# A change to a kernel

A Trainium2 kernel in raw Bass for eight cores. Each change is traced through the code before it is run; then its result is given, and at the end why.

## The inputs

From the reference program:

~~~python
D_MODEL = 1024
BATCH = 8
SEQ = 4096
DEPTH = 1
HEAD_DIM = 64
DIL_PAIRS = ((128, 1), (512, 4), (2048, 16))
DIL_HEADS_PER_GROUP = 4
DIL_HEADS = DIL_HEADS_PER_GROUP * len(DIL_PAIRS)
DIL_WIDTH = DIL_HEADS * HEAD_DIM
DIL_OUT = DIL_HEADS_PER_GROUP * HEAD_DIM
DIL_QBLOCK = 64
NA_HEADS = 8
NA_WIDTH = NA_HEADS * HEAD_DIM
GRID_W = 64
NA_KH_MAX = 8
NA_KW = 16
NA_QC = 16
NA_KC = NA_QC + NA_KW
N_EXPERTS = 16
EC_CAPACITY_FACTOR = 2
EXPERT_FF = 1024
ROPE_THETA = 10000.0
EPS = 1e-6
SPLIT_SIZES = (DIL_WIDTH, DIL_WIDTH, DIL_WIDTH, NA_WIDTH, NA_WIDTH, NA_WIDTH, D_MODEL, D_MODEL)
IN_COLS = sum(SPLIT_SIZES)
SPLIT_POINTS = tuple(sum(SPLIT_SIZES[:i + 1]) for i in range(len(SPLIT_SIZES) - 1))
def setup_inputs(seed: int = 0) -> dict:
    key = jax.random.key(seed)
    ks = jax.random.split(key, 16)
    f32 = jnp.float32
    def nrm(k, shape, scale):
        return jax.random.normal(k, shape, f32) * scale
    def gain(k, shape):
        return 1.0 + 0.05 * jax.random.normal(k, shape, f32)
    L = DEPTH
    return {
        'x': nrm(ks[0], (BATCH, SEQ, D_MODEL), 1.0),
        'norm1_g': gain(ks[1], (L, D_MODEL)),
        'w_in': nrm(ks[2], (L, D_MODEL, IN_COLS), D_MODEL ** -0.5),
        'dil_q_norm_g': gain(ks[3], (L, HEAD_DIM)),
        'dil_k_norm_g': gain(ks[4], (L, HEAD_DIM)),
        'na_q_norm_g': gain(ks[5], (L, HEAD_DIM)),
        'na_k_norm_g': gain(ks[6], (L, HEAD_DIM)),
        'na_rpb': nrm(ks[7], (L, NA_HEADS, 2 * NA_KH_MAX - 1, 2 * NA_KW - 1), 0.1),
        'w_dil_branch': nrm(ks[8], (L, DIL_OUT, D_MODEL), DIL_OUT ** -0.5),
        'w_na_branch': nrm(ks[9], (L, NA_WIDTH, D_MODEL), NA_WIDTH ** -0.5),
        'w_out': nrm(ks[10], (L, D_MODEL, D_MODEL), D_MODEL ** -0.5),
        'norm2_g': gain(ks[11], (L, D_MODEL)),
        'w_router': nrm(ks[12], (L, D_MODEL, N_EXPERTS), D_MODEL ** -0.5),
        'w_gate': nrm(ks[13], (L, N_EXPERTS, D_MODEL, EXPERT_FF), D_MODEL ** -0.5),
        'w_up': nrm(ks[14], (L, N_EXPERTS, D_MODEL, EXPERT_FF), D_MODEL ** -0.5),
        'w_down': nrm(ks[15], (L, N_EXPERTS, EXPERT_FF, D_MODEL), EXPERT_FF ** -0.5),
    }
~~~

## The kernel

This version passes the check below. Parts that the changes do not touch are left out, as marked.

~~~python
import itertools
import numpy as np
from contextlib import ExitStack
import concourse.bass as bass
import concourse.mybir as mybir
from concourse.bass_utils import run_bass_kernel_spmd
F32 = mybir.dt.float32
BF16 = mybir.dt.bfloat16
I32 = mybir.dt.int32
U32 = mybir.dt.uint32
AF = mybir.ActivationFunctionType
ALU = mybir.AluOpType
AX = mybir.AxisListType
S = 4096
D = 1024
# ... lines 16 to 31 left out
NA_ECOLS = _o
C_IDENT, C_BONES, C_RMAT, C_ONES, C_TRIU = 0, 128, 256, 384, 512
# ... lines 34 to 41 left out
def host_consts():
# ... lines 43 to 56 left out
    q2 = np.arange(512)[None, :] % 256
# ... lines 58 to 73 left out
    cosT = np.tile(cos, (4, 1))
    sinT = np.tile(sin, (4, 1))
    negm = np.zeros((128, NA_ECOLS), np.float32)
# ... lines 77 to 100 left out
CW = 256
PRE = [1, 2, 3, 4, 6, 7, 9, 10, 12, 14]
def build_program():
    nc = bass.Bass("TRN2", target_bir_lowering=False)
    def din(name, shape, dt=F32):
        return nc.dram_tensor(name, list(shape), dt, kind="ExternalInput").ap()
    def dscr(name, shape, dt):
        return nc.dram_tensor(name, list(shape), dt, kind="Internal").ap()
# ... lines 109 to 112 left out
    g2_d = din("g2rep", [128, D])
# ... lines 114 to 116 left out
    negm_d = din("negm", [128, NA_ECOLS])
# ... lines 118 to 120 left out
    wo_d = din("w_out", [D, D])
    wr_d = din("w_router", [D, 32])
# ... lines 123 to 125 left out
    out_d = nc.dram_tensor("out", [S, D], F32, kind="ExternalOutput").ap()
    qkT_d = dscr("qkT", [2560, S], BF16)
    sgT_d = dscr("sgT", [2048, S], BF16)
    v_d = dscr("vtok", [S, 1280], BF16)
    h2_d = dscr("h2", [S, D], BF16)
    wcv_d = dscr("wcv", [len(PRE), 3, 128, 8, D], BF16)
    uid = [0]
    def sbuf(es, name, shape, dtype):
        uid[0] += 1
        return es.enter_context(nc.sbuf_tensor("sb%d_%s" % (uid[0], name), list(shape), dtype))
    def psum(es, name, shape, dtype):
        uid[0] += 1
        return es.enter_context(nc.psum_tensor("ps%d_%s" % (uid[0], name), list(shape), dtype))
    def sring(es, name, n, shape, dtype):
        return [sbuf(es, "%s%d" % (name, i), shape, dtype) for i in range(n)]
# ... lines 141 to 146 stand in the diff
            return [sem("%s%d" % (name, i)) for i in range(n)]
        cst = sbuf(es, "cst", [128, C_TOTAL], F32)
        cstb = sbuf(es, "cstb", [128, C_IOTA], BF16)
        g1 = sbuf(es, "g1", [128, 8], F32)
# ... lines 151 to 154 left out
        ident_b = cstb[:, C_IDENT:C_IDENT + 128]
# ... lines 156 to 171 left out
            e.dma_start(out=wcv_d[n, m, :, c, :], in_=(wg_d, wu_d, wd_d)[m][PRE[n], c * 128:(c + 1) * 128, :]).then_inc(cv_st, 16)
        N_CONV = 24 * len(PRE)
        conv_at = iter(range(N_CONV))
        def convert_next(e, n):
# ... lines 176 to 206 stand in the diff
        a_ln = sem("a_ln")
        a_rr = sem("a_rr")
        a_xn = sem("a_xn")
        a_tr = sem("a_tr")
        a_ht = sem("a_ht")
        cs_ld = sem("cs_ld")
        w_ld = sems("w_ld", 4)
        b_mm = sem("b_mm")
        b_vact = sem("b_vact")
        b_vdve = sem("b_vdve")
        b_sig = sem("b_sig")
        b_sq = sem("b_sq")
        b_ms = sem("b_ms")
        b_ln = sem("b_ln")
        b_rstd = sem("b_rstd")
        b_nrm = sem("b_nrm")
        b_rot = sem("b_rot")
        b_t1 = sem("b_t1")
        b_t2 = sem("b_t2")
        b_add = sem("b_add")
        stg_st = sems("stg_st", NSTG)
        vst_st = sems("vst_st", NVST)
        chunks = []
        for (nm, c0, wd) in W_SEGS:
# ... lines 231 to 233 left out
        for tb in range(8):
# ... lines 235 to 237 left out
        NB1 = len(itemsB)
        for ci, (nm, col0, off) in enumerate(chunks):
# ... lines 240 to 249 left out
        NB = len(itemsB)
        first_of = {}
        chunk_end = {}
        for (n, ci, kd, a, b) in itemsB:
            first_of.setdefault(ci, n)
            chunk_end[ci] = n + 1
        nv_act, nv_dve, ng, nq, nd, nst, nvs, npair = {}, {}, {}, {}, {}, {}, {}, {}
        c_va = c_vd = c_g = c_q = c_d = c_vs = c_pair = 0
        c_st = [0] * NSTG
        for (n, ci, kd, a, b) in itemsB:
            if kd == 'v':
                if a % 2 == 0:
                    c_va += 1
                else:
                    c_vd += 1
                if a % 4 == 3:
                    c_vs += 1
            if kd == 'g':
                c_g += 1
            if kd in 'nd':
                c_q += 1
            if kd == 'd':
                c_d += 1
            if kd != 'v':
                npair[n] = c_pair
                if b % 2 == 0:
                    c_st[c_pair % NSTG] += 1
                nst[n] = c_st[c_pair % NSTG]
# ... lines 278 to 283 stand in the diff
            return vst[v_slot(n, j) % NVST][:, j % 4, :]
        def v_free(e, n, j):
            k = v_slot(n, j)
            if k > NVST:
                e.wait_ge(vst_st[k % NVST], 16 * ((k - 1) // NVST))
        def stage(n, tb):
            return stg[npair[n] % NSTG][:, (tb % 2) * 512:(tb % 2) * 512 + 512]
        def stg_free(e, n, tb):
            if tb % 2 == 0 and nst[n] > 1:
                e.wait_ge(stg_st[npair[n] % NSTG], 16 * (nst[n] - 1))
        def psA_free(e, n):
            _, ci, kd, a, b = itemsB[n]
            if kd == 'v' and a % 2 == 0:
                e.wait_ge(b_vact, nv_act[n])
            elif kd == 'v':
                e.wait_ge(b_vdve, nv_dve[n])
            elif kd == 'g':
                e.wait_ge(b_sig, ng[n])
            else:
                e.wait_ge(b_nrm, nq[n])
        def load_wchunk(e, ci):
            nm, col0, off = chunks[ci]
            if ci >= 4:
                e.wait_ge(b_mm, chunk_end[ci - 4])
            e.dma_start(out=wbf[ci % 4][:],
                        in_=win_d[:, col0:col0 + CW].rearrange("(c p) n -> p c n", p=128)).then_inc(w_ld[ci % 4], 16)
        def load_x(e, t):
            if t >= 6:
                e.wait_ge(a_xn, t - 5)
            e.dma_start(out=xt[t % 6][:], in_=x_d[t * 128:(t + 1) * 128, :]).then_inc(a_xld[t % 6], 16)
        def A_norm_act(e, t):
# ... lines 315 to 318 left out
            e.activation(out=junk[:], in_=xt[k][:], func=AF.Square, accum_out=ss[k][:]).then_inc(a_ss, 1)
# ... lines 320 to 322 left out
            e.activation(out=ll[k][:], in_=ss[k][:], func=AF.Ln, scale=1.0 / D, bias=EPS).then_inc(a_ln, 1)
# ... lines 324 to 326 left out
            e.activation(out=rr[k][:], in_=ll[k][:], func=AF.Exp, scale=-0.5).then_inc(a_rr, 1)
        def B_v_act(e, n, j):
            e.wait_ge(b_mm, n + 1)
            if j % 4 == 0:
                v_free(e, n, j)
            e.copy(out=v_stage(n, j), in_=psA[n % 4][:, 0:CW]).then_inc(b_vact, 1)
        def B_v_dve(e, n, j):
            e.wait_ge(b_mm, n + 1)
            if j % 4 == 1:
                v_free(e, n, j)
            e.tensor_copy(out=v_stage(n, j), in_=psA[n % 4][:, 0:CW]).then_inc(b_vdve, 1)
        def B_v_sp(e, n, j):
            nm, col0, off = chunks[itemsB[n][1]]
            vc = V_COL[nm] + off
            e.wait_ge(b_vact, nv_act[n])
            e.wait_ge(b_vdve, nv_dve[n])
            e.dma_start(out=v_d[(j - 3) * 128:(j + 1) * 128, vc:vc + CW].rearrange("(a p) c -> p a c", p=128),
                        in_=vst[nvs[n] % NVST][:]).then_inc(vst_st[nvs[n] % NVST], 16)
        def B_mm_pe(e, i):
# ... lines 346 to 360 left out
            ins.then_inc(b_mm, 1)
        def va_items(s):
            return range(3 * (s - 4), 3 * (s - 4) + 3) if s >= 4 else ()
        def AB_sp(e):
# ... lines 365 to 370 left out
            for s in range(NT + 4):
                if s + 6 < NT:
                    load_x(e, s + 6)
                if s == 20:
                    e.dma_start(out=cosT[:], in_=cos_d).then_inc(cs_ld, 16)
# ... lines 376 to 451 left out
        def B_act(e):
            for i in range(NB1, NB + 1):
                if i < NB:
# ... lines 455 to 459 left out
                    elif kd == 'g':
                        e.wait_ge(b_mm, n + 1)
                        stg_free(e, n, tb)
                        e.activation(out=stage(n, tb), in_=ps[:], func=AF.Sigmoid).then_inc(b_sig, 1)
                    else:
                        q = nq[n]
                        e.wait_ge(b_mm, n + 1)
                        if q > 3:
                            e.wait_ge(b_ms, q - 3)
                        e.activation(out=sqb[q % 3][:], in_=ps[:], func=AF.Square).then_inc(b_sq, 1)
                if NB1 <= i - 1 < NB:
                    n, ci, kd, j, tb = itemsB[i - 1]
                    if kd in 'nd':
# ... lines 473 to 476 left out
                        e.activation(out=lnb[q % 2][:], in_=msps[q % 2][:], func=AF.Ln, bias=EPS).then_inc(b_ln, 1)
                        e.wait_ge(b_ln, q)
                        if q > 2:
                            e.wait_ge(b_nrm, q - 2)
                        e.activation(out=rstd[q % 2][:], in_=lnb[q % 2][:], func=AF.Exp, scale=-0.5).then_inc(b_rstd, 1)
        def B_dve(e):
            e.wait_ge(cs_ld, 32)
            for i in range(NB1, NB + 3):
# ... lines 485 to 488 left out
                if NB1 <= i - 1 < NB:
                    n, ci, kd, j, tb = itemsB[i - 1]
                    if kd in 'nd':
# ... lines 492 to 497 left out
                        else:
                            if d > 4:
                                e.wait_ge(b_rot, d - 4)
                                e.wait_ge(b_t1, d - 4)
                            dst = qnb[d % 4][:]
                        if chunks[ci][0] == 'kn':
                            a_ = psA[n % 4][:].rearrange("p (a m j) -> p m a j", a=8, m=4)
                            r_ = rstd[q % 2][:].rearrange("p (a m j) -> p m a j", a=8, m=4)
                            for m in range(4):
                                ins = e.scalar_tensor_tensor(out=dst[:, m * 128:(m + 1) * 128].rearrange("p (a j) -> p a j", j=16),
                                                             in0=a_[:, m], scalar=gcol, in1=r_[:, m], op0=ALU.mult, op1=ALU.mult)
                            ins.then_inc(b_nrm, 1)
                        else:
                            e.scalar_tensor_tensor(out=dst, in0=psA[n % 4][:], scalar=gcol, in1=rstd[q % 2][:],
                                                   op0=ALU.mult, op1=ALU.mult).then_inc(b_nrm, 1)
                if NB1 <= i - 3 < NB:
                    n, ci, kd, j, tb = itemsB[i - 3]
                    if kd == 'd':
# ... lines 516 to 519 left out
                        e.tensor_tensor(out=t2[d % 2][:], in0=rotps[d % 2][:], in1=sinT[:, tb * 512:(tb + 1) * 512],
                                        op=ALU.mult).then_inc(b_t2, 1)
                        e.wait_ge(b_t2, d)
                        e.wait_ge(b_t1, d)
                        stg_free(e, n, tb)
                        e.tensor_tensor(out=stage(n, tb), in0=t1[d % 2][:], in1=t2[d % 2][:], op=ALU.add).then_inc(b_add, 1)
        def B_pool(e):
            e.wait_ge(cs_ld, 32)
            for i in range(NB1, NB + 3):
# ... lines 529 to 532 left out
                if NB1 <= i - 3 < NB:
                    n, ci, kd, j, tb = itemsB[i - 3]
                    if kd == 'd':
                        d = nd[n]
                        e.wait_ge(b_nrm, nq[n])
                        if d > 2:
                            e.wait_ge(b_add, d - 2)
                        e.tensor_tensor(out=t1[d % 2][:], in0=qnb[d % 4][:], in1=cosT[:, tb * 512:(tb + 1) * 512],
                                        op=ALU.mult).then_inc(b_t1, 1)
                    if n % 2 == 0:
                        e.wait_ge(b_mm, n + 1)
                        convert_next(e, 1)
        def B_sp(e):
            for i in range(NB1, NB + 3):
# ... lines 547 to 552 stand in the diff
                        e.wait_ge(b_sig, ng[n])
                        B_store(e, n, sgT_d, SG_ROW[nm] + off + j * 128, tb)
                if NB1 <= i - 1 < NB:
                    n, ci, kd, j, tb = itemsB[i - 1]
                    nm, col0, off = chunks[ci]
                    if kd == 'n' and tb % 2 == 1:
                        e.wait_ge(b_nrm, nq[n])
                        B_store(e, n, qkT_d, QK_ROW[nm] + off + j * 128, tb)
                if NB1 <= i - 3 < NB:
                    n, ci, kd, j, tb = itemsB[i - 3]
                    nm, col0, off = chunks[ci]
                    if kd == 'd' and tb % 2 == 1:
                        e.wait_ge(b_add, nd[n])
                        B_store(e, n, qkT_d, QK_ROW[nm] + off + j * 128, tb)
# ... lines 567 to 590 stand in the diff
        esC.close()
        ones64 = cstb[:, C_ONES:C_ONES + 64]
        qd_ld = sems("qd_ld", 2)
        vg_ld = sems("vg_ld", 2)
        c_s = sem("c_s")
        c_exp = sem("c_exp")
        c_win = sem("c_win")
        c_y = sem("c_y")
        c_d = sem("c_d")
        c_ln = sem("c_ln")
        c_rd = sem("c_rd")
        c_yT = sem("c_yT")
        pairs = [(g, hp) for g in range(3) for hp in range(2)]
        itemsC = [(pi, r, jj) for pi, (g, hp) in enumerate(pairs) for r in range(GD[g]) for jj in range(S // GD[g] // 256)]
        NC_ = len(itemsC)
        end_c = {pi: max(n for n in range(NC_) if itemsC[n][0] == pi) + 1 for pi in range(6)}
        NWIN = 8 * 6
# ... lines 608 to 611 left out
        def c_pieces(n):
# ... lines 613 to 615 left out
            for a in range(2):
                j = 2 * jj + a
                lo, seen, hi = max(0, 128 * j - 64), (128 * j + 64 if j else 0), min(L, 128 * j + 192)
                for f, t in ((lo, seen), (seen, hi)):
                    while f < t:
                        t1 = min(t, (f // 512 + 1) * 512)
# ... lines 622 to 630 left out
        def C_load_V(e, g):
            d = GD[g]
            nblk = S // d // 128
            for r in range(d):
                e.dma_start(out=Vg[g % 2][:, r * nblk:(r + 1) * nblk, :],
                            in_=v_d[:, g * 256:(g + 1) * 256].rearrange("(j p r) c -> r p j c", p=128, r=d)[r]).then_inc(vg_ld[g % 2], 16)
        def C_load_pair(e, pi):
            g, hp = pairs[pi]
            k_ = pi % 2
            row = (4 * g + 2 * hp) * 64
            if pi >= 2:
# ... lines 642 to 651 stand in the diff
            C_load_pair(e, 3)
            e.wait_ge(c_win, 16)
# ... lines 654 to 661 stand in the diff
                    pi, r, jj = itemsC[i]
                    g, hp = pairs[pi]
                    d = GD[g]
                    k_ = pi % 2
                    L = S // d
                    if i == 0 or itemsC[i - 1][0] != pi:
                        e.wait_ge(qd_ld[k_], 32 * (pi // 2 + 1))
                    if i >= 2:
                        e.wait_ge(c_exp, i - 1)
                    sp_ = sps[i % 2]
                    q3 = qD[k_][:].rearrange("p (u r) -> p r u", r=d)
                    k3 = kD[k_][:].rearrange("p (u r) -> p r u", r=d)
# ... lines 674 to 687 left out
                    ins.then_inc(c_s, 1)
                n = i - 1
                if n >= 0:
                    pi, r, jj = itemsC[n]
                    g, hp = pairs[pi]
# ... lines 693 to 695 left out
                    e.wait_ge(c_exp, n + 1)
                    for k, (a, f, w, win, o) in enumerate(c_pieces(n)):
                        first, last = c_first[win] == (n, k), c_last[win] == (n, k)
                        if first and win >= 2:
                            e.wait_ge(c_y, win - 1)
                            e.wait_ge(c_d, win - 1)
                        for bank, is_den in ((yo[win % 2], False), (do[win % 2], True)):
                            for s_ in range(2):
                                ps_ = slice(64 * s_, 64 * s_ + 64)
                                hc = (2 * hp + s_) * 64
                                lhsT = ones64 if is_den else Vg[g % 2][:, r * nblk + 2 * jj + a, hc:hc + 64]
                                ins = e.matmul(bank[ps_, o:o + w], lhsT=lhsT, rhs=pt[n % 3][:, s_, f:f + w], start=first, stop=last)
                        if last:
                            ins.then_inc(c_win, 1)
# ... lines 710 to 714 left out
            if g == 1:
                return buf.rearrange("p (u r) -> p r u", r=d)[:, w // 2, (w % 2) * 512:(w % 2) * 512 + 512]
            return buf.rearrange("p (u r) -> p r u", r=d)[:, 2 * w:2 * w + 2, :]
# ... lines 718 to 724 stand in the diff
                    f, t = c_cols(i)
                    e.wait_ge(c_s, i + 1)
                    e.activation(out=pt[i % 3][:, :, f:t], in_=sps[i % 2][:, :, f:t], func=AF.Exp, scale=0.125).then_inc(c_exp, 1)
                while nw < NWIN and c_last[nw][0] <= i - 2:
                    if nw >= 32:
                        z = nw - 32
                        e.wait_ge(c_d, nw + 1)
                        if z:
                            e.wait_ge(c_rd, z)
                        e.activation(out=lnd[:], in_=dsum[nw % 2][:], func=AF.Ln).then_inc(c_ln, 1)
                        e.wait_ge(c_ln, z + 1)
                        if z >= 2:
                            e.wait_ge(c_yT, z - 1)
                        e.activation(out=rdC[nw % 2][:], in_=lnd[:], func=AF.Exp, scale=-1.0).then_inc(c_rd, 1)
# ... lines 739 to 744 stand in the diff
                    e.wait_ge(c_win, w + 1)
                    ya, da = c_tokens(yacc[hp][:], w), c_tokens(dacc[hp][:], w)
                    yp, dp = c_like(yo[w % 2][:], w), c_like(do[w % 2][:], w)
                    if g == 0:
                        e.tensor_copy(out=da, in_=dp).then_inc(c_d, 1)
                        e.tensor_copy(out=ya, in_=yp).then_inc(c_y, 1)
                    elif g == 1:
                        e.wait_ge(c_d, 8 * hp + 8)
                        e.wait_ge(c_y, 8 * hp + 8)
                        e.tensor_tensor(out=da, in0=dp, in1=da, op=ALU.add).then_inc(c_d, 1)
                        e.tensor_tensor(out=ya, in0=yp, in1=ya, op=ALU.add).then_inc(c_y, 1)
                    else:
                        e.wait_ge(c_d, 16 + 8 * hp + 8)
                        e.wait_ge(c_y, 16 + 8 * hp + 8)
# ... lines 759 to 761 left out
                        e.tensor_tensor(out=c_like(dsum[w % 2][:], w), in0=dp, in1=da, op=ALU.add).then_inc(c_d, 1)
                        e.tensor_tensor(out=c_like(ysum[w % 2][:], w), in0=yp, in1=ya, op=ALU.add).then_inc(c_y, 1)
                z = w - 1 - 32
                if z >= 0:
                    g, hp = pairs[(w - 1) // 8]
                    e.wait_ge(c_rd, z + 1)
                    e.wait_ge(c_y, w)
# ... lines 769 to 799 stand in the diff
        d_eh = sem("d_eh")
        d_s = sem("d_s")
        d_exp = sem("d_exp")
        d_blk = sem("d_blk")
# ... lines 804 to 812 left out
        def na_high(i):
            return (4, 8, 0) if i == 0 else ((7, 8, 0) if i < 7 else (7, 4, 0))
        def D_load_pair(e, hp):
# ... lines 816 to 847 stand in the diff
            ncol, c0 = NA_NCOL[m], NA_COL0[m]
            if first and blk >= 2:
                e.wait_ge(d_att, blk - 1)
            seen = NA_COL0[m - 1] + NA_NCOL[m - 1] - c0 if fresh and m else 0
            spans = [(0, seen), (seen, ncol)] if seen else [(0, ncol)]
            for is_den in (False, True):
                bank = (db if is_den else yb)[blk % 2]
                for (f, t) in spans:
# ... lines 856 to 868 stand in the diff
                    hp, i, m = G // 32, (G % 32) // 4, G % 4
                    k_ = hp % 2
                    if G % 32 == 0:
                        e.wait_ge(d_eh, 2 * hp + 2)
                        e.wait_ge(q2_ld[k_], 32 * (hp // 2 + 1))
# ... lines 874 to 878 left out
                    q3 = q2[k_][:].rearrange("p (r c) -> p r c", c=64)
                    for s_ in range(2):
                        bs = slice(64 * s_, 64 * s_ + 64)
                        e.matmul(sp_[:, s_, 0:w], lhsT=k2[k_][bs, (i * 4 + m) * 128:(i * 4 + m + 1) * 128],
                                 rhs=q3[bs, NA_ROW0[i]:NA_ROW0[i] + nr, NA_COL0[m]:NA_COL0[m] + ncol], start=True, stop=False)
                    vo = NA_VOFF[(NA_VAR[i], m)]
                    for s_ in range(2):
                        for hf in range(2):
                            ps_ = slice(64 * hf, 64 * hf + 64)
                            ins = e.matmul(sp_[ps_, s_, 0:w], lhsT=ident8[:, 64 * hf:64 * hf + 64],
                                           rhs=Eh[(2 * hp + s_) % 4][:, vo:vo + w], start=False, stop=True)
                    ins.then_inc(d_s, 1)
                n = G - 5
                if n >= 0:
                    hp, i, m = n // 32, (n % 32) // 4, n % 4
                    D_pv(e, n, na_high(i), hp * 9 + i + 1, fresh=True, first=(m == 0), last=(m == 3 and i == 7))
                n = G - 1
# ... lines 896 to 910 stand in the diff
                    i, m = (G % 32) // 4, G % 4
                    w = NA_NROW[i] * NA_NCOL[m]
                    e.wait_ge(d_s, G + 1)
                    e.activation(out=ptn[G % 6][:, :, 0:w], in_=spn[G % 2][:, :, 0:w], func=AF.Exp, scale=0.125).then_inc(d_exp, 1)
                n = G - 5
                if n >= 0 and n % 4 == 0 and (n % 32) // 4 >= 1:
                    B = (n // 32) * 9 + (n % 32) // 4
                    e.wait_ge(d_blk, B + 1)
                    if na:
                        e.wait_ge(d_ra, na)
                    e.activation(out=lnb_[:], in_=db[B % 2][:, 4:8, :], func=AF.Ln).then_inc(d_ln, 1)
                    na += 1
                    e.wait_ge(d_ln, na)
                    if B >= 2:
# ... lines 925 to 932 stand in the diff
                nr = 4 if b in (0, 8) else 8
                t0 = 0 if b == 0 else (8 * b - 4) * 64
                e.wait_ge(d_blk, B + 1)
# ... lines 936 to 940 left out
                e.reciprocal(out=rdn[B % 2][:, 0:256], in_=db[B % 2][:, 0:4, :]).then_inc(d_rd, 1)
                e.wait_ge(d_rd, B + 1)
                if nr == 8:
# ... lines 944 to 975 stand in the diff
        xt2_ld = sems("xt2_ld", 2)
        out_st = sems("out_st", 2)
        h2_st = sems("h2_st", 2)
        e_br = sem("e_br")
        e_m = sem("e_m")
# ... lines 981 to 995 left out
        def tile_at(u, off):
            t = (u - off) // 4
            return t if (u - off) % 4 == 0 and 0 <= t < NT else None
# ... lines 999 to 1008 stand in the diff
                    e.wait_ge(e_h2b, t + 1)
                    e.dma_start(out=h2_d[t * 128:(t + 1) * 128, :], in_=h2b[t % 2][:]).then_inc(h2_st[t % 2], 16)
                t = tile_at(u, 21)
                if t is not None:
                    e.wait_ge(e_x1, 2 * t + 2)
                    e.dma_start(out=out_d[t * 128:(t + 1) * 128, :], in_=x1[t % 2][:]).then_inc(out_st[t % 2], 16)
                t = tile_at(u, 16)
                if t is not None:
                    if t >= 2:
                        e.wait_ge(e_x1, 2 * t - 2)
# ... lines 1019 to 1026 stand in the diff
                    tb, j = q // 16, q % 16
                    ob, hf = j // 2, j % 2
                    e.wait_ge(e_m, 2 * (q + 1))
                    if tb >= 2 and j == 0:
                        e.wait_ge(e_px, 8 * (tb - 1))
                    e.tensor_tensor(out=mT[tb % 2][:, ob, hf * 256:(hf + 1) * 256], in0=m1[q % 2][:], in1=m2[q % 2][:],
                                    op=ALU.add).then_inc(e_mT, 1)
        def E_dve(e):
            e.wait_ge(d_att, NBLK)
            e.wait_ge(wr_ld, 32)
            for u in range(NU):
                t = tile_at(u, 24)
                if t is not None:
                    k_ = t % 3
                    e.wait_ge(e_rs, t + 1)
                    e.reciprocal(out=rr2[k_][:], in_=rs2[k_][:]).then_inc(e_rr, 1)
# ... lines 1043 to 1046 left out
                    e.scalar_tensor_tensor(out=h2f[t % 2][:], in0=x1[t % 2][:], scalar=rr2[k_][:, 0:1], in1=g2r[:],
                                           op0=ALU.mult, op1=ALU.mult).then_inc(e_h2f, 1)
                t = tile_at(u, 21)
                if t is not None:
# ... lines 1051 to 1055 left out
                    for ch in range(2):
                        csl = slice(ch * 512, (ch + 1) * 512)
                        e.wait_ge(e_px, 2 * t + ch + 1)
                        e.tensor_tensor(out=x1[t % 2][:, csl], in0=psX[ch][:], in1=xt2[t % 2][:, csl], op=ALU.add).then_inc(e_x1, 1)
                q = half_at(u, 1)
                if q is not None:
# ... lines 1062 to 1065 left out
                    e.wait_ge(sg_ld[tb % 2], 16 * (tb // 2 + 1))
                    if q >= 2:
                        e.wait_ge(e_mT, q - 1)
                    e.tensor_tensor(out=m1[q % 2][:], in0=psE[q % 2][:, 0:256], in1=sg[tb % 2][:, ob, hsl], op=ALU.mult).then_inc(e_m, 1)
                    e.tensor_tensor(out=m2[q % 2][:], in0=psE[q % 2][:, 256:512], in1=sg[tb % 2][:, 8 + ob, hsl], op=ALU.mult).then_inc(e_m, 1)
            e.wait_ge(e_lg, NT)
            e.tensor_copy(out=lg_all[:].rearrange("p t e -> p (t e)"), in_=lgp[:]).then_inc(e_lgc, 1)
        def E_pe(e):
            e.wait_ge(d_att, NBLK)
            e.wait_ge(br_ld, 32)
            e.wait_ge(wr_ld, 32)
            for u in range(NU):
# ... lines 1078 to 1103 left out
                if t is not None:
                    tb, a = t // 4, t % 4
                    if t == 0:
                        e.wait_ge(wo_ld, 128)
# ... lines 1108 to 1116 left out
                if q is not None:
# ... lines 1118 to 1122 left out
                    if q >= 2:
                        e.wait_ge(e_m, 2 * (q - 1))
                    for c in range(2):
                        e.matmul(bk[:, 0:256], lhsT=PA[:, c, osl], rhs=yAT[:, c, tsl], start=(c == 0), stop=(c == 1))
                    for c in range(4):
                        ins = e.matmul(bk[:, 256:512], lhsT=PB[:, c, osl], rhs=attnT[:, c, tsl], start=(c == 0), stop=(c == 3))
# ... lines 1129 to 1141 stand in the diff
                    e.wait_ge(e_lT, t + 1)
                    if t >= 2:
                        e.wait_ge(e_lg, t - 1)
                    e.copy(out=lS[t % 2][:], in_=lTp[:, 0:128]).then_inc(e_lS, 1)
                t = tile_at(u, 28)
                if t is not None:
                    for hf in range(2):
# ... lines 1149 to 1151 left out
                        e.copy(out=h2T[t % 2][:, hf * 4:hf * 4 + 4, :], in_=tpF[hf][:]).then_inc(e_h2T, 1)
                t = tile_at(u, 26)
                if t is not None:
# ... lines 1155 to 1157 left out
                    e.copy(out=h2b[t % 2][:], in_=h2f[t % 2][:]).then_inc(e_h2b, 1)
                t = tile_at(u, 22)
                if t is not None:
# ... lines 1161 to 1163 left out
                        e.wait_ge(e_rs, t)
                    e.activation(out=junk2[:], in_=x1[t % 2][:], func=AF.Square, accum_out=ss2[k_][:]).then_inc(e_ss, 1)
                    e.wait_ge(e_ss, t + 1)
                    if t >= 3:
# ... lines 1168 to 1174 stand in the diff
                e.wait_ge(out_st[k], 16 * 16)
                e.wait_ge(h2_st[k], 16 * 16)
        esG = ExitStack()
        wgu = sring(esG, "wgu", 4, [128, 8, D], BF16)
        wdn = sring(esG, "wdn", 2, [128, 8, D], BF16)
# ... lines 1180 to 1232 left out
        def F_dve(e):
            nv = [0]
            def step(ins):
# ... lines 1236 to 1244 left out
            e.tensor_tensor(out=affT[:].rearrange("p e i -> p i e"), in0=sh[:],
                            in1=sm[:, :, None].to_broadcast([128, NT, NE]), op=ALU.mult).then_inc(f_aff, 1)
            base = cst[:, C_IOTA + 1:C_IOTA + 4]
            step(e.memset(got[0][:], 0.0))
            e.tensor_scalar(out=mid[:], in0=base, scalar1=0.25, scalar2=None, op0=ALU.mult).then_inc(f_mid, 1)
# ... lines 1250 to 1253 left out
            for r in range(N_ROUND):
# ... lines 1255 to 1262 left out
                if r + 1 < N_ROUND:
                    e.scalar_tensor_tensor(out=mid[:], in0=base, scalar=0.25 ** (r + 2), in1=g1_[:, 3:4].to_broadcast([128, 3]),
                                           op0=ALU.mult, op1=ALU.add).then_inc(f_mid, 1)
# ... lines 1266 to 1621 left out
def kernel(x, norm1_g, w_in, dil_q_norm_g, dil_k_norm_g, na_q_norm_g, na_k_norm_g, na_rpb,
           w_dil_branch, w_na_branch, w_out, norm2_g, w_router, w_gate, w_up, w_down):
    x = np.asarray(x, np.float32)
    consts, cosT, sinT, negm, dri, dci = host_consts()
# ... lines 1626 to 1631 left out
    shared = dict(w_in=f(w_in[0]), g1=g1, gv=gv, g2rep=g2rep, consts=consts, cosT=cosT, sinT=sinT,
                  negm=negm, nabias=nabias, w_dil_branch=f(w_dil_branch[0]), w_na_branch=f(w_na_branch[0]),
# ... lines 1634 to 1644 left out
~~~

## The check

Each version is built for the chip and then run in the instruction-level simulator with its race detector on. The run must end, and the outputs must be finite and agree with the reference within bounds. A version can fail by a data race, a semaphore race, a deadlock, NaN or inf, wrong values, a read of memory that it has not written, or a refusal by the build. The simulator fills memory that was never written with NaN and refuses most reads of bytes that still belong to an earlier tile.

## Change 1, to the kernel above

~~~diff
--- before.py
+++ after.py
@@ -141,6 +141,13 @@
     def pring(es, name, n, shape, dtype):
         return [psum(es, "%s%d" % (name, i), shape, dtype) for i in range(n)]
     with ExitStack() as es:
+        def place(off, name, shape, dtype):
+            with ExitStack() as t:
+                if off:
+                    sbuf(t, "gap", [128, off // 2], BF16)
+                return sbuf(t, name, shape, dtype)
+        def places(off, step, name, n, shape, dtype):
+            return [place(off + step * i, "%s%d" % (name, i), shape, dtype) for i in range(n)]
         def sem(name):
             return es.enter_context(nc.semaphore(name))
         def sems(name, n):
@@ -176,31 +183,32 @@
             for k in itertools.islice(conv_at, n):
                 convert(e, k)
         NSTG, NVST = 8, 8
+        KB = 1024
+        cosT = place(16 * KB, "cosT", [128, S], F32)
+        sinT = place(48 * KB, "sinT", [128, S], F32)
+        wbf = places(0, 4 * KB, "wbf", 4, [128, 8, CW], BF16)
+        vst = places(32 * KB, 2 * KB, "vst", NVST, [128, 4, CW], BF16)
+        hT = place(64 * KB, "hT", [128, 8, S], BF16)
+        stg = places(128 * KB, 2 * KB, "stg", NSTG, [128, 1024], BF16)
+        xt = places(144 * KB, 4 * KB, "xt", 6, [128, D], F32)
+        xn = places(168 * KB, 2 * KB, "xn", 3, [128, D], BF16)
+        junk = place(174 * KB, "junk", [128, D], BF16)
+        ss = places(176 * KB, 32, "ss", 6, [128, 1], F32)
+        ll = places(176 * KB + 192, 32, "ll", 6, [128, 1], F32)
+        rr = places(176 * KB + 384, 32, "rr", 6, [128, 1], F32)
+        sqb = places(144 * KB, KB, "sqb", 3, [128, 512], BF16)
+        lnb = places(147 * KB, 2 * KB, "lnb", 2, [128, 512], F32)
+        rstd = places(151 * KB, 2 * KB, "rstd", 2, [128, 512], F32)
+        qnb = places(155 * KB, KB, "qnb", 4, [128, 512], BF16)
+        t1 = places(159 * KB, 2 * KB, "t1", 2, [128, 512], F32)
+        t2 = places(163 * KB, 2 * KB, "t2", 2, [128, 512], F32)
         esB = ExitStack()
-        hT = sbuf(esB, "hT", [128, 8, S], BF16)
-        cosT = sbuf(esB, "cosT", [128, S], F32)
-        sinT = sbuf(esB, "sinT", [128, S], F32)
-        wbf = sring(esB, "wbf", 4, [128, 8, CW], BF16)
-        vst = sring(esB, "vst", NVST, [128, 4, CW], BF16)
         psA = pring(esB, "psA", 4, [128, 512], F32)
         esA = ExitStack()
-        xt = sring(esA, "xt", 6, [128, D], F32)
-        junk = sbuf(esA, "junk", [128, D], BF16)
-        ss = sring(esA, "ss", 6, [128, 1], F32)
-        ll = sring(esA, "ll", 6, [128, 1], F32)
-        rr = sring(esA, "rr", 6, [128, 1], F32)
-        xn = sring(esA, "xn", 3, [128, D], BF16)
         tp = pring(esA, "tp", 2, [128, 8, 128], BF16)
         esA.close()
         msps = pring(esB, "msps", 2, [128, 512], F32)
         rotps = pring(esB, "rotps", 2, [128, 512], F32)
-        sqb = sring(esB, "sqb", 3, [128, 512], BF16)
-        lnb = sring(esB, "lnb", 2, [128, 512], F32)
-        rstd = sring(esB, "rstd", 2, [128, 512], F32)
-        qnb = sring(esB, "qnb", 4, [128, 512], BF16)
-        t1 = sring(esB, "t1", 2, [128, 512], F32)
-        t2 = sring(esB, "t2", 2, [128, 512], F32)
-        stg = sring(esB, "stg", NSTG, [128, 1024], BF16)
         esB.close()
         a_xld = sems("a_xld", 6)
         a_ss = sem("a_ss")
@@ -278,6 +286,8 @@
                 if b % 2 == 1:
                     c_pair += 1
             nv_act[n], nv_dve[n], ng[n], nq[n], nd[n], nvs[n] = c_va, c_vd, c_g, c_q, c_d, c_vs
+            if kd == 'd':
+                c_st_d = list(c_st)
         def v_slot(n, j):
             return nvs[n] if j % 4 == 3 else nvs[n] + 1
         def v_stage(n, j):
@@ -547,6 +557,8 @@
                 if i < NB:
                     n, ci, kd, j, tb = itemsB[i]
                     nm, col0, off = chunks[ci]
+                    if nm == 'ga' and n == first_of[ci]:
+                        C_early(e)
                     if kd == 'v' and j % 4 == 3:
                         B_v_sp(e, n, j)
                     elif kd == 'g' and tb % 2 == 1:
@@ -567,24 +579,34 @@
         def B_store(e, n, dst, r0, tb):
             k = npair[n] % NSTG
             e.dma_start(out=dst[r0:r0 + 128, (tb - 1) * 512:(tb + 1) * 512], in_=stg[k][:]).then_inc(stg_st[k], 16)
+        def B_read(e):
+            e.wait_ge(b_sig, c_g)
+            e.wait_ge(b_nrm, c_q)
+            e.wait_ge(b_ln, c_q)
+            e.wait_ge(b_t2, nd[NB - 1])
+            e.wait_ge(b_vact, c_va)
+            e.wait_ge(b_vdve, c_vd)
         def B_done(e):
             for k in range(NSTG):
                 e.wait_ge(stg_st[k], 16 * c_st[k])
             for k in range(NVST):
                 e.wait_ge(vst_st[k], 16 * ((c_vs + NVST - 1 - (k - 1) % NVST) // NVST))
-        esCE = ExitStack()
-        yAT = sbuf(esCE, "yAT", [128, 2, S], BF16)
+        yAT = place(0, "yAT", [128, 2, S], BF16)
+        qD = places(16 * KB, 16 * KB, "qD", 2, [128, S], BF16)
+        kD = places(24 * KB, 16 * KB, "kD", 2, [128, S], BF16)
+        Vg = places(48 * KB, 16 * KB, "Vg", 2, [128, 32, 256], BF16)
+        O_EH = 80 * KB + 8288
+        O_C = O_EH + 2 * 8288
+        yacc = places(O_C, 16 * KB, "yacc", 2, [128, S], F32)
+        dacc = places(O_C + 32 * KB, 16 * KB, "dacc", 2, [128, S], F32)
+        ysum = places(O_C + 64 * KB, 2 * KB, "ysum", 2, [128, 512], F32)
+        dsum = places(O_C + 68 * KB, 2 * KB, "dsum", 2, [128, 512], F32)
+        rdC = places(O_C + 72 * KB, 2 * KB, "rdC", 2, [128, 512], F32)
+        ident8 = place(O_C + 76 * KB, "ident8", [128, 128], BF16)
+        O_PT = O_C + 76 * KB + 256
+        lnd = place(O_PT, "lndC", [128, 512], F32)
+        pt = places(O_PT + 2 * KB, 2 * KB, "pt", 3, [128, 2, 512], BF16)
         esC = ExitStack()
-        qD = sring(esC, "qD", 2, [128, S], BF16)
-        kD = sring(esC, "kD", 2, [128, S], BF16)
-        Vg = sring(esC, "Vg", 2, [128, 32, 256], BF16)
-        yacc = sring(esC, "yacc", 2, [128, S], F32)
-        dacc = sring(esC, "dacc", 2, [128, S], F32)
-        pt = sring(esC, "pt", 3, [128, 2, 512], BF16)
-        ysum = sring(esC, "ysum", 2, [128, 512], F32)
-        dsum = sring(esC, "dsum", 2, [128, 512], F32)
-        lnd = sbuf(esC, "lndC", [128, 512], F32)
-        rdC = sring(esC, "rdC", 2, [128, 512], F32)
         sps = pring(esC, "sps", 2, [128, 2, 512], F32)
         yo = pring(esC, "yo", 2, [128, 512], F32)
         do = pring(esC, "do", 2, [128, 512], F32)
@@ -642,10 +664,17 @@
                 e.wait_ge(c_s, end_c[pi - 2])
             e.dma_start(out=qD[k_][:], in_=qkT_d[row:row + 128, :]).then_inc(qd_ld[k_], 16)
             e.dma_start(out=kD[k_][:], in_=qkT_d[768 + row:768 + row + 128, :]).then_inc(qd_ld[k_], 16)
+        def C_early(e):
+            e.wait_ge(b_t1, nd[NB - 1])
+            e.wait_ge(b_t2, nd[NB - 1])
+            for k in range(NSTG):
+                e.wait_ge(stg_st[k], 16 * c_st_d[k])
+            for k in range(NVST):
+                e.wait_ge(vst_st[k], 16 * ((NB1 // 4 + NVST - 1 - (k - 1) % NVST) // NVST))
+            C_load_pair(e, 0)
+            C_load_V(e, 0)
         def C_sp(e):
             B_done(e)
-            C_load_pair(e, 0)
-            C_load_V(e, 0)
             C_load_pair(e, 1)
             C_load_V(e, 1)
             C_load_pair(e, 2)
@@ -654,8 +683,12 @@
             C_load_V(e, 2)
             C_load_pair(e, 4)
             C_load_pair(e, 5)
+            D_load_V(e, 0)
+            D_load_pair(e, 0)
+            D_load_pair(e, 1)
+            D_load_V(e, 1)
         def C_pe(e):
-            B_done(e)
+            B_read(e)
             e.wait_ge(cstb_rdy, 2)
             for i in range(NC_ + 1):
                 if i < NC_:
@@ -718,7 +751,6 @@
         def c_like(ap, win):
             return ap.rearrange("p (r u) -> p r u", r=2) if pairs[win // 8][0] == 2 else ap
         def C_act(e):
-            B_done(e)
             nw = 0
             for i in range(NC_ + 4):
                 if i < NC_:
@@ -739,6 +771,7 @@
                     nw += 1
         def C_dve(e):
             B_done(e)
+            e.tensor_scalar(out=ident8[:], in0=ident_b, scalar1=8.0, scalar2=None, op0=ALU.mult).then_inc(d_id8, 1)
             for w in range(NWIN + 1):
                 if w < NWIN:
                     g, hp = pairs[w // 8]
@@ -769,31 +802,36 @@
                     e.tensor_tensor(out=c_tokens(yAT[:, hp, :], w - 1), in0=c_like(ysum[(w - 1) % 2][:], w - 1),
                                     in1=c_like(rdC[(w - 1) % 2][:], w - 1), op=ALU.mult).then_inc(c_yT, 1)
         def C_pool(e):
+            e.wait_ge(b_mm, NB)
+            e.dma_start(out=negm[:], in_=negm_d).then_inc(nm_ld, 16)
+            for h in range(2):
+                D_load_bias(e, h)
             for w in range(40):
                 e.wait_ge(c_win, w + 4)
                 convert_next(e, 1)
+                if w == 15:
+                    e.wait_ge(nm_ld, 16)
+                    D_bias(e, 0)
+                    D_bias(e, 1)
         def C_done(e):
             e.wait_ge(c_yT, 16)
-        esDE = ExitStack()
-        attnT = sbuf(esDE, "attnT", [128, 4, S], BF16)
-        PA = sbuf(esDE, "PA", [128, 2, D], BF16)
-        PB = sbuf(esDE, "PB", [128, 4, D], BF16)
+        q2, k2 = qD, kD
+        negm = place(80 * KB, "negm", [128, NA_ECOLS], BF16)
+        Eh = places(O_EH, 8288, "Eh", 4, [128, NA_ECOLS], BF16)
+        O_D = O_EH + 4 * 8288
+        attnT = place(O_D, "attnT", [128, 4, S], BF16)
+        PA = place(O_D + 32 * KB, "PA", [128, 2, D], BF16)
+        PB = place(O_D + 36 * KB, "PB", [128, 4, D], BF16)
+        rdn = places(O_D + 44 * KB, 2 * KB, "rdn", 2, [128, 512], F32)
+        lnb_ = place(O_D + 48 * KB, "lnb_", [128, 256], F32)
+        ptn = places(O_PT, 1888, "ptn", 6, [128, 2, 465], BF16)
         esD = ExitStack()
-        q2 = sring(esD, "q2", 2, [128, S], BF16)
-        k2 = sring(esD, "k2", 2, [128, S], BF16)
-        Vn = sbuf(esD, "Vn", [128, 32, 512], BF16)
-        negm = sbuf(esD, "negm", [128, NA_ECOLS], BF16)
-        Eh = sring(esD, "Eh", 4, [128, NA_ECOLS], BF16)
-        ptn = sring(esD, "ptn", 6, [128, 2, 465], BF16)
-        rdn = sring(esD, "rdn", 2, [128, 512], F32)
-        lnb_ = sbuf(esD, "lnb_", [128, 256], F32)
-        ident8 = sbuf(esD, "ident8", [128, 128], BF16)
         spn = pring(esD, "spn", 2, [128, 2, 512], F32)
         yb = pring(esD, "yb", 2, [128, 8, 64], F32)
         db = pring(esD, "db", 2, [128, 8, 64], F32)
         esD.close()
         nm_ld = sem("nm_ld")
-        vn_ld = sem("vn_ld")
+        vn_ld = sems("vn_ld", 2)
         q2_ld = sems("q2_ld", 2)
         nb_ld = sems("nb_ld", 4)
         d_id8 = sem("d_id8")
@@ -816,32 +854,48 @@
             k_ = hp % 2
             if hp >= 2:
                 e.wait_ge(d_s, 32 * (hp - 1))
+            else:
+                e.wait_ge(c_s, end_c[4 + hp])
             e.dma_start(out=q2[k_][:], in_=qkT_d[1536 + hp * 128:1536 + hp * 128 + 128, :]).then_inc(q2_ld[k_], 16)
             e.dma_start(out=k2[k_][:], in_=qkT_d[2048 + hp * 128:2048 + hp * 128 + 128, :]).then_inc(q2_ld[k_], 16)
+        def D_load_V(e, half):
+            e.wait_ge(c_win, 32 if half == 0 else NWIN)
+            for m in range(4):
+                for a in range(8):
+                    e.dma_start(out=Vg[1 - half][a * 16:(a + 1) * 16, :, :].rearrange("j (i m) c -> j m i c", m=4)[:, m],
+                                in_=v_d[:, 768 + half * 256:768 + half * 256 + 256].rearrange("(i a m j) c -> a m j i c", a=8, m=4, j=16)[a, m]).then_inc(vn_ld[half], 16)
         def D_sp(e):
             C_done(e)
-            for hp in range(4):
-                D_load_pair(e, hp)
+            e.dma_start(out=wr[:], in_=wr_d.rearrange("(c p) e -> p c e", p=128)).then_inc(wr_ld, 16)
+            e.dma_start(out=g2r[:], in_=g2_d).then_inc(wr_ld, 16)
+            D_load_pair(e, 2)
+            D_load_pair(e, 3)
+            for tb in range(2):
+                e.wait_ge(d_s, 32 * (3 + tb))
+                load_gates(e, tb)
         def D_load_bias(e, h):
             if h >= 4:
                 e.wait_ge(d_s, 32 * (h // 2 - 1))
             e.dma_start(out=Eh[h % 4][:], in_=nabias_d[h]).then_inc(nb_ld[h % 4], 16)
+        def D_bias(e, h):
+            e.wait_ge(nb_ld[h % 4], 16 * (h // 4 + 1))
+            e.tensor_tensor(out=Eh[h % 4][:], in0=Eh[h % 4][:], in1=negm[:], op=ALU.add).then_inc(d_eh, 1)
         def D_pool(e):
             C_done(e)
-            e.dma_start(out=negm[:], in_=negm_d).then_inc(nm_ld, 16)
-            for h in range(4):
+            for h in range(2, 4):
                 D_load_bias(e, h)
             e.dma_start(out=PA[:], in_=wa_d.rearrange("(c p) n -> p c n", p=128)).then_inc(br_ld, 16)
             e.dma_start(out=PB[:], in_=wb_d.rearrange("(c p) n -> p c n", p=128)).then_inc(br_ld, 16)
-            e.wait_ge(nm_ld, 16)
-            for h in range(8):
+            for h in range(2, 8):
                 if h >= 4:
                     D_load_bias(e, h)
-                e.wait_ge(nb_ld[h % 4], 16 * (h // 4 + 1))
-                e.tensor_tensor(out=Eh[h % 4][:], in0=Eh[h % 4][:], in1=negm[:], op=ALU.add).then_inc(d_eh, 1)
+                D_bias(e, h)
                 if h >= 3:
                     convert_next(e, 6)
             convert_next(e, N_CONV)
+            e.wait_ge(d_blk, 18)
+            for c in range(8):
+                e.dma_start(out=WO[:, c, :], in_=wo_d[c * 128:(c + 1) * 128, :]).then_inc(wo_ld, 16)
         def D_pv(e, n, part, blk, fresh, first, last):
             hp, i, m = n // 32, (n % 32) // 4, n % 4
             r0, nr, br = part
@@ -856,13 +910,13 @@
                     for s_ in range(2):
                         ps_ = slice(64 * s_, 64 * s_ + 64)
                         h = 2 * hp + s_
-                        lhsT = ones64 if is_den else Vn[:, i * 4 + m, h * 64:(h + 1) * 64]
+                        lhsT = ones64 if is_den else Vg[1 - hp // 2][:, i * 4 + m, (h % 4) * 64:(h % 4 + 1) * 64]
                         p3 = ptn[n % 6][:, s_, r0 * ncol:(r0 + nr) * ncol].rearrange("p (r c) -> p r c", c=ncol)
                         ins = e.matmul(bank[ps_, br:br + nr, c0 + f:c0 + t], lhsT=lhsT, rhs=p3[:, :, f:t], start=first, stop=last and t == ncol)
             if last:
                 ins.then_inc(d_blk, 1)
         def D_pe(e):
-            C_done(e)
+            e.wait_ge(c_exp, NC_)
             e.wait_ge(d_id8, 1)
             for G in range(NGD + 5):
                 if G < NGD:
@@ -896,15 +950,14 @@
                 if 0 <= n < NGD:
                     hp, i, m = n // 32, (n % 32) // 4, n % 4
                     if n == 0:
-                        e.wait_ge(vn_ld, 16 * 32)
+                        e.wait_ge(c_y, NWIN)
+                        e.wait_ge(c_d, NWIN)
+                    if n % 64 == 0:
+                        e.wait_ge(vn_ld[n // 64], 16 * 32)
                     e.wait_ge(d_exp, n + 1)
                     D_pv(e, n, na_low(i), hp * 9 + i, fresh=(i == 0), first=(m == 0 and i == 0), last=(m == 3))
         def D_act(e):
-            C_done(e)
-            for m in range(4):
-                for a in range(8):
-                    e.dma_start(out=Vn[a * 16:(a + 1) * 16, :, :].rearrange("j (i m) c -> j m i c", m=4)[:, m],
-                                in_=v_d[:, 768:1280].rearrange("(i a m j) c -> a m j i c", a=8, m=4, j=16)[a, m]).then_inc(vn_ld, 16)
+            e.wait_ge(c_rd, 16)
             na = 0
             for G in range(NGD + 3):
                 if G < NGD:
@@ -925,8 +978,6 @@
                         e.wait_ge(d_att, B - 1)
                     e.activation(out=rdn[B % 2][:, 256:512], in_=lnb_[:], func=AF.Exp, scale=-1.0).then_inc(d_ra, 1)
         def D_dve(e):
-            C_done(e)
-            e.tensor_scalar(out=ident8[:], in0=ident_b, scalar1=8.0, scalar2=None, op0=ALU.mult).then_inc(d_id8, 1)
             na = 0
             for B in range(NBLK):
                 hp, b = B // 9, B % 9
@@ -944,32 +995,30 @@
                     e.wait_ge(d_ra, na)
                 e.tensor_tensor(out=attnT[:, hp, t0:t0 + nr * 64], in0=yb[B % 2][:, 0:nr, :].rearrange("p r c -> p (r c)"),
                                 in1=rdn[B % 2][:, 0:nr * 64], op=ALU.mult).then_inc(d_att, 1)
+        wr = place(O_D + 49 * KB, "wr", [128, 8, 32], F32)
+        g2r = place(O_D + 50 * KB, "g2r", [128, D], F32)
+        xt2 = places(O_D + 54 * KB, 4 * KB, "xt2", 2, [128, D], F32)
+        sg = places(16 * KB, 16 * KB, "sg", 2, [128, 16, 512], BF16)
+        mT = places(48 * KB, 8 * KB, "mT", 2, [128, 8, 512], BF16)
+        WO = place(64 * KB, "WO", [128, 8, D], BF16)
+        m1 = places(80 * KB, KB, "m1", 2, [128, 256], F32)
+        m2 = places(82 * KB, KB, "m2", 2, [128, 256], F32)
+        x1 = places(84 * KB, 4 * KB, "x1", 2, [128, D], F32)
+        junk2 = place(92 * KB, "junk2", [128, D], BF16)
+        h2f = places(94 * KB, 4 * KB, "h2f", 2, [128, D], F32)
+        h2b = places(102 * KB, 2 * KB, "h2b", 2, [128, D], BF16)
+        h2T = places(106 * KB, 4 * KB, "h2T", 2, [128, 8, 128], F32)
+        lS = places(114 * KB, KB // 2, "lS", 2, [128, 128], F32)
+        ss2 = places(115 * KB, 32, "ss2", 3, [128, 1], F32)
+        rs2 = places(115 * KB + 96, 32, "rs2", 3, [128, 1], F32)
+        rr2 = places(115 * KB + 192, 32, "rr2", 3, [128, 1], F32)
         esE = ExitStack()
-        WO = sbuf(esE, "WO", [128, 8, D], BF16)
-        wr = sbuf(esE, "wr", [128, 8, 32], F32)
-        g2r = sbuf(esE, "g2r", [128, D], F32)
-        sg = sring(esE, "sg", 2, [128, 16, 512], BF16)
         psE = pring(esE, "psE", 2, [128, 512], F32)
         psX = pring(esE, "psX", 2, [128, 512], F32)
         lgp = psum(esE, "lgp", [128, 512], F32)
         lTp = psum(esE, "lTp", [128, 512], F32)
-        lS = sring(esE, "lS", 2, [128, 128], F32)
-        m1 = sring(esE, "m1", 2, [128, 256], F32)
-        m2 = sring(esE, "m2", 2, [128, 256], F32)
-        mT = sring(esE, "mT", 2, [128, 8, 512], BF16)
-        xt2 = sring(esE, "xt2", 2, [128, D], F32)
-        x1 = sring(esE, "x1", 2, [128, D], F32)
-        junk2 = sbuf(esE, "junk2", [128, D], BF16)
-        ss2 = sring(esE, "ss2", 3, [128, 1], F32)
-        rs2 = sring(esE, "rs2", 3, [128, 1], F32)
-        rr2 = sring(esE, "rr2", 3, [128, 1], F32)
-        h2f = sring(esE, "h2f", 2, [128, D], F32)
-        h2b = sring(esE, "h2b", 2, [128, D], BF16)
         tpF = pring(esE, "tpF", 2, [128, 4, 128], F32)
-        h2T = sring(esE, "h2T", 2, [128, 8, 128], F32)
         esE.close()
-        esDE.close()
-        esCE.close()
         wr_ld = sem("wr_ld")
         wo_ld = sem("wo_ld")
         sg_ld = sems("sg_ld", 2)
@@ -999,10 +1048,13 @@
         def half_at(u, off):
             q = u - off
             return q if 0 <= q < 128 else None
+        def load_gates(e, tb):
+            if tb >= 2:
+                e.wait_ge(e_m, 32 * (tb - 1))
+            e.dma_start(out=sg[tb % 2][:],
+                        in_=sgT_d[:, tb * 512:(tb + 1) * 512].rearrange("(o p) t -> p o t", p=128)).then_inc(sg_ld[tb % 2], 16)
         def E_sp(e):
             e.wait_ge(d_att, NBLK)
-            e.dma_start(out=wr[:], in_=wr_d.rearrange("(c p) e -> p c e", p=128)).then_inc(wr_ld, 16)
-            e.dma_start(out=g2r[:], in_=g2_d).then_inc(wr_ld, 16)
             for u in range(NU):
                 t = tile_at(u, 26)
                 if t is not None:
@@ -1019,8 +1071,6 @@
                     e.dma_start(out=xt2[t % 2][:], in_=x_d[t * 128:(t + 1) * 128, :]).then_inc(xt2_ld[t % 2], 16)
         def E_pool(e):
             e.wait_ge(d_att, NBLK)
-            for c in range(8):
-                e.dma_start(out=WO[:, c, :], in_=wo_d[c * 128:(c + 1) * 128, :]).then_inc(wo_ld, 16)
             for u in range(NU):
                 q = half_at(u, 2)
                 if q is not None:
@@ -1129,13 +1179,6 @@
                     ins.then_inc(e_br, 1)
         def E_act(e):
             e.wait_ge(d_att, NBLK)
-            def load_gates(tb):
-                if tb >= 2:
-                    e.wait_ge(e_m, 32 * (tb - 1))
-                e.dma_start(out=sg[tb % 2][:],
-                            in_=sgT_d[:, tb * 512:(tb + 1) * 512].rearrange("(o p) t -> p o t", p=128)).then_inc(sg_ld[tb % 2], 16)
-            load_gates(0)
-            load_gates(1)
             for u in range(NU):
                 t = tile_at(u, 31)
                 if t is not None:
@@ -1168,7 +1211,7 @@
                         e.wait_ge(e_rr, t - 2)
                     e.activation(out=rs2[k_][:], in_=ss2[k_][:], func=AF.Sqrt, scale=1.0 / D, bias=EPS).then_inc(e_rs, 1)
                 if u % 16 == 2 and 2 <= (u - 2) // 16 + 1 < 8:
-                    load_gates((u - 2) // 16 + 1)
+                    load_gates(e, (u - 2) // 16 + 1)
         def E_done(e):
             e.wait_ge(e_lgc, 1)
             for k in range(2):
~~~

### Trace

1. Diff, in order.
 - `place`/`places`: SBUF at a fixed byte offset above the common base, freed at once, so overlap is checked only by semaphores.
 - A/B buffers get offsets: `wbf` 0, `cosT` 16K, `vst` 32K, `sinT` 48K, `hT` 64K, `stg` 128K, `xt` 144K and so on.
 - `c_st_d`, `C_early`: the first dilated loads move into `B_sp`.
 - `B_read` replaces `B_done` in `C_pe`; `C_act` loses `B_done`.
 - C buffers get offsets; `ident8` moves into `C_dve`; `negm` and biases 0, 1 move into `C_pool`.
 - D: `q2, k2 = qD, kD`; `Vn` becomes two halves in `Vg`; `vn_ld` becomes two semaphores; `D_pe`, `D_act` and `D_dve` lose `C_done`.
 - E: buffers get offsets; the `wr`, `g2r`, `WO` and first gate loads move earlier.

2. Byte map, relative to the base. `O_EH` = 81920+8288 = 90208. `O_C` = 106784: `yacc` 106784–139552, `dacc` –172320, `ysum[0]` 172320–174368, `ysum[1]` –176416, `dsum` –180512, `rdC` –184608, `ident8` –184864, `lnd` –186912, `pt` –193056. `O_D` = 123360: `attnT` –156128, `PA`/`PB` –168416, `rdn[0]` –170464, `rdn[1]` –172512, `lnb_` 172512–173536, `wr` –174560, `g2r` –178656, `xt2` –186848. `ptn` is 184864–196192. The largest end is 196192 plus a base whose small tensors are partly left out; the 208 KiB (212992 bytes) that the Trainium skill's SBUF page calls usable leaves over 16 KiB for it.

3. Does `C_early` overwrite live B data? It loads `qD[0]`/`kD[0]` on 16–32K (`cosT`) and `Vg[0]` on 48–64K (`sinT`). It waits `b_t1` and `b_t2` to `nd[NB - 1]`, the last readers of both tables. `vst` at 32–48K and `wbf` are untouched. Source rows are covered by `stg_st` to `c_st_d` and by the `vst_st` waits. Could SP wait for its own later store? Only if a 'd' chunk directly precedes 'ga'; the chunk order is left out, so nothing is concluded.

4. Later C loads: `C_load_pair(e, 1)` on 32–48K and `Vg[1]` on 64–80K follow `B_done`, which needs every store, hence every sigmoid and every matmul on `hT`. `C_pool` writes `negm` and `Eh[0:2]` over `hT` after `b_mm >= NB`; only matmuls read `hT` then. Casting DMAs stay on gpsimd, as the skill's DMA page requires.

5. PSUM for `C_pe`: `B_read` covers `b_sig`, `b_nrm`, `b_ln`, `b_t2`, `b_vact` and `b_vdve`, which cover the readers of `psA`, `msps` and `rotps`. `C_act` without `B_done` writes `pt`/`lnd` above 184864, clear of B's end near 180.8K; its `rdC` writes touch only old `rr` bytes, ACT's own phase A data, and come after `c_d`, itself after DVE's `B_done`. Closed.

6. `Vg` reuse: half 0 goes to `Vg[1]` after `c_win >= 32`; group 1 is windows 16–31, so its readers are done. Half 1 goes to `Vg[0]` after 48. `Vg[1 - hp // 2]` reads slot 1 for hp 0, 1 and slot 0 for hp 2, 3, with `vn_ld[n // 64]` waited at n = 0 and 64. `q2[0]` waits `end_c[4]` and `q2[1]` waits `end_c[5]`, the final users. These agree.

7. `D_pe`: `spn` takes the banks of `sps` and waits `c_exp >= NC_`; `yb`/`db` take those of `yo`/`do` and wait `c_y` and `c_d` at NWIN = 48. `ptn` over `pt`: the exp waits `d_s`, issued on PE after the last C matmul, and matmuls complete in program order by the skill's TensorE page. Closed.

8. `D_act`: `C_done` (`c_yT >= 16`) became `e.wait_ge(c_rd, 16)`. Which C bytes does ACT overwrite? `lnb_` 172512–173536 lies wholly in `ysum[0]`, and the last 192 bytes of `rdn[1]` do too. Who last reads `ysum[0]`? In `C_dve`, windows 32–47 write `ysum[w % 2]`, and the tail multiplies window w-1 into `yAT`. At w = 47 DVE issues the adds (`c_d` 48, `c_y` 48), then the tail for window 46: it reads `ysum[46 % 2]` = `ysum[0]` and raises `c_yT` to 15. At w = 48 window 47 reads `ysum[1]` and raises it to 16. So the `ysum[0]` read is issued after the increment of `c_y` to 48.

9. Does `c_rd >= 16` imply `c_yT >= 15`? In `C_act`, z = 15 has `if z >= 2: e.wait_ge(c_yT, z - 1)`, that is 14, which is window 45. Window 46 is not included. `c_rd` 16 is also what lets window 47's tail run, so it precedes the end of the tails rather than following it.

10. Could the route through PE supply it? ACT's first Ln is at n = 4, G = 9, B = 1: `e.wait_ge(d_blk, 2)`, with na = 0 so no `d_ra` wait. The `d_att` wait comes later and only for B >= 2. `d_blk` reaches 2 when n = 7, m = 3, low part, is issued at G = 8. Before that PE has waited `c_exp`, `d_id8` (the first C_dve instruction), `d_eh` 2 (biases added in `C_pool`), `q2_ld`, `vn_ld[0]` (`c_win` 32), `d_exp`, and `c_y`/`c_d` at 48. The first `d_att` wait in `D_pv` is for blk = 2, reached by the high part of n = 4 at G = 9, after that `d_blk`. Exp G = 9 needs `d_s` 10, issued ahead of that high part. None carries `c_yT` 15. Lines 874–878 in the score loop are left out; no printed line there or elsewhere gives PE that wait.

11. Thus the ACT Ln write of `lnb_` and the DVE read of `ysum[0]` for window 46 touch the same bytes with no semaphore between them. The Exp into `rdn[1][:, 256:512]` meets the same read over 192 bytes. In practice the DVE read probably comes first, since several D steps lie between, so values would likely survive; an ordering check does not depend on that.

12. Remaining places. `PA`/`PB`, `wr`, `g2r` and `Eh[2:4]` follow `C_done`. `attnT` over `yacc`/`dacc` is written by the DVE that alone reads them, after `d_blk`, hence after `c_y` and `c_d` 48. `sg` waits `d_s` 96 and 128; `WO` on `Vg[1]` waits `d_blk >= 18`, all blocks of hp 0 and 1. `xt2[1]` over `ptn` and `ident8` follows `d_att` NBLK. These hold.

13. Weighing: the missing order in steps 8–11 exists on every schedule and is first met at B = 1 of D. The `C_early` chunk order is unseen and carries little weight. The forecast is a data race between ACT's `lnb_`/`rdn[1]` writes and DVE's last read of `ysum[0]`.

Verdict before the run: it fails with a data race (chance of passing: 14 in 100).

### Result

The version failed with a data race.

~~~text
RaceCondition: Single-core race (core 0)
WRITE(sb151_qD0) without proper synchronization with prior op WRITE(sb151_qD0) that updates qd_ld0 to 16, but this WRITE only waited on qd_ld0 >= 0. Both are SDMA packets (numbered per (queue, engine) ring, over the whole run, in the order their producers registered them): prior is packets on HWDGE queue of SP (qSPDynamicHW) engines 0,1,2,3,4,5,6,7,8,9,10,11,12,13,14,15 (#158 on engine 0); current is packets on HWDGE queue of SP (qSPDynamicHW) engines 0,1,2,3,4,5,6,7,8,9,10,11,12,13,14,15 (#169 on engine 0): same ring (engine 0), but no packet from #158 up to (not including) #169 carries DMB o [cut]
Prior Instruction I-27799 :  SP DMACopy out=[dt.bfloat16@sb151_qD0_set:[[4096, 128], [1, 4096]]] in=[dt.bfloat16@qkT_set:[[4096, 128], [1, 4096]]] queue=qSPDynamicHW mode=Copy oob_is_err=True cce_op=AluOpType.bypass single_packet=False ant_dge_precooked=True  update:S[qd_ld0]+=16
Current Instruction I-27836 :  SP DMACopy out=[dt.bfloat16@sb151_qD0_set:[[4096, 128], [1, 4096]]] in=[dt.bfloat16@qkT_set:[[4096, 128], [1, 4096]]] queue=qSPDynamicHW mode=Copy oob_is_err=True cce_op=AluOpType.bypass single_packet=False ant_dge_precooked=True  update:S[qd_ld0]+=16
~~~

## Trying a fix

The message names two writes of `qD0`, both SP copies that raise `qd_ld0` by 16, the later having waited for no count of it. `B_sp` calls `C_early` at `if nm == 'ga' and n == first_of[ci]`. The gate has 1024 columns and `CW` is 256, so that line of the change holds at four chunks. One call issues three copies and a chunk issues eight stores: the 11 from #158 to #169. The message is cut at its barrier text. The repair tried here makes one call, at the earliest 'ga' chunk; a wait on `qd_ld0` would leave repeated loads and counts. Steps 8 to 11 of the trace found another missing order, ACT's `lnb_` and `rdn[1]` over DVE's last read of `ysum[0]`; `C_done` before the first Ln supplies it.

~~~diff
--- before.py
+++ after.py
@@ -558,5 +558,5 @@
                     n, ci, kd, j, tb = itemsB[i]
                     nm, col0, off = chunks[ci]
-                    if nm == 'ga' and n == first_of[ci]:
+                    if n == min(first_of[c] for c, ch in enumerate(chunks) if ch[0] == 'ga'):
                         C_early(e)
                     if kd == 'v' and j % 4 == 3:
@@ -969,4 +969,6 @@
                 if n >= 0 and n % 4 == 0 and (n % 32) // 4 >= 1:
                     B = (n // 32) * 9 + (n % 32) // 4
+                    if na == 0:
+                        C_done(e)
                     e.wait_ge(d_blk, B + 1)
                     if na:
~~~

With one call, `qd_ld[0]` reaches 32 for pair 0 and pair 2 follows `c_s`, so each count again stands for one pair. `c_yT` 16 needs only `c_rd` 16, which ACT has already passed, so the wait before Ln closes no cycle. No bytes are added. The remaining risk is a fault later than the early loads: most overlaps in C, D and E, and the left-out code that follows them, have not been shown to hold by the failed run. Chance of passing: 77 in 100.

The patched version passed the check.

The pass confirms the single `C_early` call. The added `C_done(e)` was not tested alone, and the patched version was not run on a chip. The patch cures the fault. It gives up ACT's first D Ln beside C's last product; `c_yT` 15 would do. "a chunk issues eight stores" was guessed from left-out loop lines. The count of four 'ga' chunks is inferred too, since the lines that fill `chunks` are left out; the message itself shows only two of the loads. "`c_yT` 16 needs only `c_rd` 16" is false: the last product also waits for `c_y` 48.

## Why change 1 failed

The deciding rule is on the Trainium skill's DMA page: sharing a queue or an engine does not order the writes of two DMAs, and the dependent one must be issued after a wait on the first one's completion semaphore. Before the change `C_load_pair(e, 0)` stood once, after `B_done` in `C_sp`, and the next load of that buffer waited for `c_s`, behind PE's wait on `qd_ld`.

A run on a chip could be harmed. The repeated bytes are identical, but four calls raise `qd_ld[0]` to 128 instead of 32. `e.wait_ge(qd_ld[k_], 32 * (pi // 2 + 1))` asks 64 for pair 2 and 96 for pair 4, so neither wait holds PE for its own load. Stale q/k could then be read; this was not run.

The trace in hindsight. The forecast was right, but by a wrong cause: it rested on `lnb_` and `rdn[1]` against `ysum[0]`, not on `qD0`. Step 3 examined `C_early` as if called once and never tested the guard per chunk. Step 13 weighed `C_early` only by its chunk order, "unseen and carries little weight", and so forecast the wrong pair; the repeated calls race earlier, in phase B. Its remark that the order missing in steps 8 to 11 is first met at B = 1 of D stands. Step 5 has a harmless slip: it says that the `rdC` writes touch "only old `rr` bytes", but `rdC[0]` starts at 180512, inside `ll` (180416–180608), which is also ACT's own phase A data.

Steps 8 to 11 recount correctly on the printed lines, but no run reported that pair. The patched version closes it, since it adds `C_done(e)` before the first `Ln` of `D_act`. Step 3's self-wait doubt rests on left-out lines, and its "Only if" is too narrow, since a 'd' chunk after 'ga' would make SP wait for its own later stores as well; the patched version still calls `C_early` at the first 'ga' chunk and ends, so neither order is present.

To carry over. When a once-only prefetch is hung on a per-chunk condition in a loop, count how often the condition is true over the whole segment, then recompute every semaphore total the prefetch raises.
